# A change to a kernel

A Trainium2 kernel in Tile for eight cores. Each change is traced through the code before it is run; then its result is given, and at the end why.

## The inputs

From the reference program:

~~~python
D_MODEL = 2048
BATCH = 1
SEQ = 128
DEPTH = 1
DEC_BATCH = 1
DEC_SEQ = 512
PAST_LEN = 128
GRID_W = 64
N_HEADS = 8
QK_NOPE_DIM = 128
ROPE_DIM = 64
V_DIM = 128
KV_RANK = 256
ATTN_W = N_HEADS * V_DIM
CONV_W = D_MODEL - ATTN_W
CONV_K = 3
Q_COLS = N_HEADS * (QK_NOPE_DIM + ROPE_DIM)
IN_COLS = Q_COLS + KV_RANK + ROPE_DIM + 3 * CONV_W
D_FF = -(-8 * D_MODEL // (3 * 256)) * 256
Q_BLOCK = 128
ROPE_THETA = 10000.0
EPS = 1e-6
kernel_name = "hybrid_mla_shortconv_diffusion_step"
_drawn_inputs = setup_float32
def setup_float32(seed: int = 0) -> dict:
    key = jax.random.key(0)
    ks = jax.random.split(key, 24)
    f32 = jnp.float32
    def nrm(k, shape, s=1.0):
        return jax.random.normal(k, shape, f32) * s
    def gain(k, shape):
        return 1.0 + 0.05 * jax.random.normal(k, shape, f32)
    return {
        'x_prompt': nrm(ks[0], (BATCH, SEQ, D_MODEL)),
        'x_sample': nrm(ks[1], (DEC_BATCH, DEC_SEQ, D_MODEL)),
        'cache_ckv': nrm(ks[2], (DEC_BATCH, DEPTH, PAST_LEN, KV_RANK)),
        'cache_krope': nrm(ks[3], (DEC_BATCH, DEPTH, PAST_LEN, ROPE_DIM)),
        'c': nrm(ks[4], (DEC_BATCH, D_MODEL)),
        'c_ctx': nrm(ks[5], (D_MODEL,)),
        'w_ada': nrm(ks[6], (DEPTH, D_MODEL, 6 * D_MODEL), 0.5 * D_MODEL ** -0.5),
        'b_ada': nrm(ks[7], (DEPTH, 6 * D_MODEL), 0.02),
        'g_norm1': gain(ks[8], (DEPTH, D_MODEL)),
        'w_in': nrm(ks[9], (DEPTH, D_MODEL, IN_COLS), D_MODEL ** -0.5),
        'g_kv': gain(ks[10], (DEPTH, KV_RANK)),
        'w_uk': nrm(ks[11], (DEPTH, KV_RANK, N_HEADS, QK_NOPE_DIM), KV_RANK ** -0.5),
        'w_uv': nrm(ks[12], (DEPTH, KV_RANK, N_HEADS, V_DIM), KV_RANK ** -0.5),
        'w_conv': nrm(ks[13], (DEPTH, CONV_K, CONV_W), CONV_K ** -0.5),
        'g_attn_out': gain(ks[14], (DEPTH, ATTN_W)),
        'g_conv_out': gain(ks[15], (DEPTH, CONV_W)),
        'w_out': nrm(ks[16], (DEPTH, D_MODEL, D_MODEL), D_MODEL ** -0.5),
        'g_norm2': gain(ks[17], (DEPTH, D_MODEL)),
        'w_gate_up': nrm(ks[18], (DEPTH, D_MODEL, 2 * D_FF), D_MODEL ** -0.5),
        'w_down': nrm(ks[19], (DEPTH, D_FF, D_MODEL), D_FF ** -0.5),
        'g_final': gain(ks[20], (D_MODEL,)),
    }
def setup_float32(seed=0):
    import zlib
    import numpy as np
    out = dict(_drawn_inputs(seed))
    spreads = {}
    factors = {'cache_krope': 3.351, 'g_attn_out': 5.654, 'g_conv_out': 5.62, 'g_norm2': 4.099}
    for name, (base, spread) in spreads.items():
        noise = np.random.default_rng([zlib.crc32(name.encode()), seed]).standard_normal(out[name].shape)
        drawn = base * np.exp(spread * noise) if base else spread * noise
        out[name] = __import__('jax').numpy.asarray(drawn.astype(out[name].dtype))
    for name, factor in factors.items():
        out[name] = (out[name] * factor).astype(out[name].dtype)
    return out
def setup_inputs():
    return {k: jnp.asarray(v).astype(jnp.bfloat16) for k, v in setup_float32(0).items()}
~~~

## The kernel

This version passes the check below. Parts that the changes do not touch are left out, as marked.

~~~python
import numpy as np
import ml_dtypes
from concourse import mybir
import concourse.bass as bass
BF = mybir.dt.bfloat16
F32 = mybir.dt.float32
AF = mybir.ActivationFunctionType
ALU = mybir.AluOpType
AX = mybir.AxisListType
EPS = 1e-6
ALL8 = ("core_a", "core_b", "hbm")
GROUPS = [list(range(8))]
SCALE = float((128 + 64) ** -0.5)
def input_shard_spec():
    return {
        "x_sample": (None, ALL8, None),
        "x_prompt": (None, ALL8, None),
        "g_norm1": (None, ALL8),
        "g_norm2": (None, ALL8),
        "g_attn_out": (None, ALL8),
        "g_conv_out": (None, ALL8),
        "w_conv": (None, None, ALL8),
# ... lines 23 to 27 left out
def _constants():
    bf = ml_dtypes.bfloat16
    ident = np.eye(128, dtype=np.float32)
    rot = np.zeros((128, 3, 64), np.float32)
# ... lines 32 to 38 left out
    wide = np.zeros((128, 48), np.float32)
    for p in range(128):
        wide[p, 16 + p % 16] = 1.0
    selg = np.zeros((128, 2, 128), np.float32)
    for r in range(8):
        for g in range(2):
            selg[r * 2 + g, g, 16 * r:16 * r + 16] = 1.0
    cb = np.concatenate([ident, rot.reshape(128, 192), wide, selg.reshape(128, 256)], axis=1).astype(bf)
    rows = np.repeat(np.arange(8, dtype=np.float32), 64)
    cols = np.tile(np.arange(64, dtype=np.float32), 8)
    inv = (np.float32(10000.0) ** (-np.arange(16, dtype=np.float32) / np.float32(16))).astype(np.float32)
# ... lines 50 to 57 left out
def kernel(tc, ins, outs):
    nc = tc.nc
    PE, ACT, DVE, PL, SP = nc.tensor, nc.scalar, nc.vector, nc.gpsimd, nc.sync
# ... lines 61 to 63 left out
    def dep(inst, after):
        tc.add_manual_dep(inst.ins, after.ins.name,
                          mybir.DependencyInfo(mybir.DependencyClass.Sync, mybir.DependencyReason.DATA),
                          reason="pace")
    with tc.sbuf_pool(name="sb", bufs=1) as pool, \
# ... lines 69 to 71 left out
        def at(name, shape, dt, off):
            return pool.tile(shape, dt, name=name, offset=off)
        def nbytes(shape, dt):
            n = 1
            for s in shape[1:]:
                n *= s
            n *= 4 if dt == F32 else 2
            return (n + 63) // 64 * 64
        class Region:
            def __init__(self, size):
                self.base = top[0]
                self.size = size
                top[0] += size
                self.cur = 0
            def reset(self):
                self.cur = 0
            def __call__(self, name, shape, dt):
                t = at(name, shape, dt, self.base + self.cur)
                self.cur += nbytes(shape, dt)
                assert self.cur <= self.size, (name, self.cur, self.size)
                return t
        def big():
            return psb.tile([128, 1024], F32, name="big")
        def small(shape, dt):
            return pss.tile(shape, dt, name="small")
        R1 = Region(47104)
        R1b = Region(32768)
        R2 = Region(46 * 1024)
        RM = Region(20480)
        RY = Region(20608)
        RP = Region(212800 - top[0])
        cb = RP("cb", [128, 624], BF)
        ident = cb[:, 0:128]
        rotm = cb[:, 128:320].rearrange("p (a d) -> p a d", a=3)
        wide = cb[:, 320:368]
        selg = cb[:, 368:624].rearrange("p (g q) -> p g q", g=2)
        ones_c = RP("ones_c", [128, 1], BF)
        ones_h = RP("ones_h", [8, 128], BF)
        ones_d = RP("ones_d", [8, 128], BF)
        mhalf = RP("mhalf", [128, 1], F32)
        eps_t = RP("eps_t", [128, 1], F32)
        vecT = RP("vecT", [128, 21], F32)
        xr = RP("xr", [128, 2, 8, 80], BF)
        sgc = RP("sgc", [128, 32], F32)
        cT = RP("cT", [128, 2, 16], BF)
        blk = RP("blk", [128, 2, 2, 2], F32)
        modg = RP("modg", [128, 8, 8], F32)
        modT = RP("modT", [128, 3, 2, 2], F32)
        g2row = RP("g2row", [2, 256], BF)
        b2row = RP("b2row", [2, 256], BF)
        g2all = RP("g2all", [16, 256], BF)
        G2 = RP("G2", [128, 2, 256], F32)
        gF = RP("gF", [128, 256], BF)
        gkv = RP("gkv", [80, 256], BF)
        st = RP("st", [128, 64], F32)
        wo = RP("wo", [128, 16, 256], BF)
        x2 = RP("x2", [128, 2, 640], F32)
        X2o = RP("X2o", [128, 5, 256], BF)
        Rn = RP("Rn", [128, 640], F32)
        rowc = RP("rowc", [1, 640], BF)
        rowa = RP("rowa", [1, 640], BF)
        rowy = RP("rowy", [1, 640], BF)
        rg_c = RP("rg_c", [8, 640], BF)
        rg_a = RP("rg_a", [8, 640], BF)
        rg_y = RP("rg_y", [8, 640], BF)
        crow = RP("crow", [32, 128], BF)
        cg = RP("cg", [128, 8, 2, 80], BF)
        yl = [RP(f"yl{m}", [128, 642], BF) for m in range(2)]
        sqt = RP("sqt", [128, 640], BF)
        bias = RP("bias", [128, 8], F32)
# ... lines 142 to 144 left out
        ada1 = [R1(f"ada1_{a}", [128, 16, 256], BF) for a in range(2)]
        x_own = R1("x_own", [80, 2048], BF)
        xhat = R1("xhat", [80, 2048], BF)
        wckv = R1("wckv", [128, 16, 320], BF)
        wq = R1("wq", [128, 16, 256], BF)
        adaX = [ada1[0], ada1[1], at("ada_2", [128, 16, 256], BF, R1.base + 24576), at("ada_5", [128, 16, 256], BF, R1.base + 24576 + 10240)]
        ckT = at("ckT", [128, 2, 640], BF, R1.base + 16384 + 4096)
        hown = R1("hown", [128, 16, 80], BF)
        wcv = [R1b(f"wcv{i}", [128, 16, 128], BF) for i in range(3)]
        hg = [R1b(f"hg{i}", [128, 8, 4, 80], BF) for i in range(4)]
        mc = RM("mc", [128, 8, 640], BF)
# ... lines 156 to 158 left out
        rowsB = R2("rowsB", [7, 128], BF)
# ... lines 160 to 171 left out
        V = R2("V", [128, 6, 128], BF)
# ... lines 173 to 175 left out
        P = [R2(f"P{i}", [128, 640], BF) for i in range(5)]
        PT = R2("PT", [128, 5, 512], BF)
# ... lines 178 to 180 left out
        cvr = R2("cvr", [128, 640], BF)
        cvs = R2("cvs", [128, 640], BF)
# ... lines 183 to 186 left out
        yc = R2("yc", [128, 641], F32)
        pid = SP.partition_id()
        ACT.dma_start(out=x_own[0:64, :], in_=ins["x_sample"][0])
        ACT.dma_start(out=x_own[64:80, :], in_=ins["x_prompt"][0])
        ACT.dma_start(out=cb[:], in_=cb_d[:, :])
        ACT.dma_start(out=crow[0:16, :], in_=ins["c_ctx"].rearrange("(k p) -> k p", p=128))
        ACT.dma_start(out=crow[16:32, :], in_=ins["c"][0].rearrange("(k p) -> k p", p=128))
        ACT.preload_act_table_set("natural_log_exp_and_others")
        PL.memset(eps_t[:], EPS)
        PL.memset(mhalf[:], -0.5)
# ... lines 197 to 202 left out
        def ada_src(a, k0, k1):
            return ins["w_ada"][0, k0 * 128:k1 * 128, bass.ds(pid * 256 + a * 2048, 256)].rearrange("(k p) n -> p k n", p=128)
        GN1, BAD, GN2, GAT, GCV, WCV = 0, 2, 14, 16, 17, 18
# ... lines 206 to 213 left out
        def w_in_src(c0, n, dyn, k0=0, k1=16):
            c = bass.ds(pid * dyn + c0, n) if dyn else slice(c0, c0 + n)
            return ins["w_in"][0, k0 * 128:k1 * 128, c].rearrange("(k p) n -> p k n", p=128)
        def ld_wq(k0, k1):
            return SP.dma_start(out=wq[:, k0:k1, :], in_=w_in_src(0, 256, 192, k0, k1))
        ld_wq(0, 8)
        ld_wq(8, 12)
        def rsq(dst, src, tmp):
            n = src.shape[0]
            ACT.activation(tmp, src, AF.Ln, bias=eps_t[0:n, :])
            ACT.activation(dst, tmp, AF.Exp, scale=-0.5)
        def warm(n, cols=512):
            pw = small([128, 512], F32)
            for _ in range(n):
                PE.matmul(pw[:, 0:cols], lhsT=ident, rhs=cb[:, 0:cols], start=True, stop=True)
# ... lines 229 to 235 left out
        pt = small([128, 32], BF)
# ... lines 237 to 246 left out
        pm = big()
        pmv = pm[:].rearrange("p (m x) -> p m x", m=2)
        def ada_mm(a, h):
            for m in range(2):
                for k in range(8 * h, 8 * h + 8):
                    PE.matmul(pmv[:, m, 2 * a:2 * a + 2], lhsT=ada1[a][:, k, m * 128:(m + 1) * 128], rhs=cT[:, :, k],
                              start=(k == 0), stop=(k == 15))
# ... lines 254 to 260 left out
        pt = small([128, 14], BF)
        PE.transpose(pt[:], rowsA[:], ident[0:14, 0:14])
        DVE.tensor_copy(vecT[:, 0:14], pt[:])
        ada_mm(0, 0)
        ada_mm(0, 1)
        def bcol(a):
            return vecT[:, BAD:BAD + 12].rearrange("p (m a) -> p m a", m=2)[:, :, a].unsqueeze(2).broadcast_to([128, 2, 2])
        DVE.tensor_tensor(blk[:, :, 0, :], pmv[:, :, 2:4], bcol(1), ALU.add)
        DVE.scalar_tensor_tensor(blk[:, :, 0, :], blk[:, :, 0, :], 1.0,
                                 vecT[:, GN1:GN1 + 2].unsqueeze(2).broadcast_to([128, 2, 2]), ALU.add, ALU.mult)
        blk_done = DVE.tensor_tensor(blk[:, :, 1, :], pmv[:, :, 0:2], bcol(0), ALU.add)
        cc_cm = tc.collective(
            replica_groups=GROUPS, sems=16,
            shared_outs=[modg[:]] + [t[:] for t in hg] + [xr[:], cg[:], mc[:], ma[:], rg_c[:], rg_a[:], rg_y[:], g2all[:], X2o[:]]
            + [t[:] for t in yg])
        cc = cc_cm.__enter__()
        sem = iter(cc.sems)
        def send(out, in_, **kw):
            s = next(sem)
            n = cc.remote_dma_broadcast_einops(out, in_, remote_sem=s, **kw)
            cc.wait_inc(s, n, acquire=[out])
        send(modg[:], blk[:].rearrange("p m a g -> p (m a g)"), repeat="R p x -> S p R x")
        mv = modg[:].rearrange("p r (m a g) -> p (r m) a g", m=2, a=2)
        mods = []
        for c in range(4):
            n = 2 if c == 0 else 4
            for g, lo, hi in ((1, 0, 64), (0, 64, 80)):
                k = 4 * c
                hv = hown[:, k:k + n, lo:hi]
                DVE.tensor_tensor(hv, hv, mv[:, k:k + n, 0, g].unsqueeze(2).broadcast_to([128, n, hi - lo]), ALU.mult)
                last = DVE.tensor_tensor(hv, hv, mv[:, k:k + n, 1, g].unsqueeze(2).broadcast_to([128, n, hi - lo]), ALU.add)
                for k in range(4 * c + n, 4 * c + 4):
                    ACT.activation(hown[:, k, lo:hi], hown[:, k, lo:hi], AF.Identity, bias=mv[:, k, 1, g:g + 1], scale=mv[:, k, 0, g:g + 1])
            mods.append(last)
            send(hg[c][:], hown[:, 4 * c:4 * c + 4, :], repeat="R p k t -> S p R k t")
        dep(ld_wq(12, 16), mods[0])
        for h in range(2):
            dep(SP.dma_start(out=wckv[:, 8 * h:8 * h + 8, :], in_=w_in_src(1536, 320, 0, 8 * h, 8 * h + 8)), mods[3])
        for h in range(2):
            PL.tensor_copy(wq[:, 8 * h:8 * h + 8, 192:256], wckv[:, 8 * h:8 * h + 8, 256:320])
        def ld_conv(i, after=None):
            for h in range(2):
                d = SP.dma_start(out=wcv[i][:, 8 * h:8 * h + 8, :], in_=w_in_src(1856 + 1024 * i, 128, 128, 8 * h, 8 * h + 8))
                if after is not None:
                    dep(d, after)
        ld_conv(2)
        SP.dma_start(out=gkv[:], in_=ins["g_kv"][0:1, :].broadcast_to([80, 256]))
        SP.dma_start(out=cos_f[:], in_=cf_d[0:64, 0:1024])
        pt = small([128, 7], BF)
        PE.transpose(pt[:], rowsB[:], ident[0:7, 0:7])
        DVE.tensor_copy(vecT[:, 14:21], pt[:])
        def hs(k, prompt):
            t = hg[k // 4]
            return t[:, :, k % 4, 64:80] if prompt else t[:, :, k % 4, 0:64]
        def step(ps, w, c0, k):
            PE.matmul(ps[:, 0:512], lhsT=w[:, k, c0:c0 + 128], rhs=hs(k, 0), start=(k == 0), stop=(k == 15))
            return PE.matmul(ps[:, 512:640], lhsT=w[:, k, c0:c0 + 128], rhs=hs(k, 1), start=(k == 0), stop=(k == 15))
        def part(ps, w, k0, k1, c0=0):
            for k in range(k0, k1):
                last = step(ps, w, c0, k)
            return last
        warm(10)
        pq, pr = big(), big()
        part(pq, wq, 0, 4)
        warm(1)
        part(pq, wq, 4, 8)
        warm(6)
        part(pq, wq, 8, 12)
        warm(1)
        part(pq, wq, 12, 16)
        warm(4)
        part(pr, wq, 0, 8, 128)
        pr_last = part(pr, wq, 8, 16, 128)
        ACT.copy(qn[:], pq[:, 0:640])
        ACT.copy(tall[:], pr[:, 0:512])
        DVE.tensor_copy(qr[:, 512:640], pr[0:64, 512:640])
        DVE.tensor_copy(krT[:, 640:768], pr[64:128, 512:640])
        ld_conv(1, pr_last)
        SP.dma_start(out=ckc[:], in_=ins["cache_ckv"][0, 0])
        SP.dma_start(out=krc[:], in_=ins["cache_krope"][0, 0])
        SP.dma_start(out=wuk[:], in_=ins["w_uk"][0, :, 0, :].rearrange("(k p) n -> p k n", p=128))
        SP.dma_start(out=wuv[:], in_=ins["w_uv"][0, :, 0, :].rearrange("(k p) n -> p k n", p=128))
# ... lines 343 to 373 left out
        def ld_ada(a, buf, after):
            for h in range(2):
                dep(SP.dma_start(out=adaX[buf][:, 8 * h:8 * h + 8, :], in_=ada_src(a, 8 * h, 8 * h + 8)), after)
        ld_ada(2, 0, u_end)
        ld_ada(4, 1, u_end)
        def scores(i):
            s = big()
            if i < 4:
                q0, segs = i * 128, ((0, 512), (512, 640))
            else:
                q0, segs = 512, ((640, 768),)
            o = segs[0][0]
            for a, b in segs:
                PE.matmul(s[:, a - o:b - o], lhsT=qn[:, q0:q0 + 128], rhs=kT[:, a:b], start=True, stop=False)
                PE.matmul(s[:, a - o:b - o], lhsT=qr[:, q0:q0 + 128], rhs=krT[:, a:b], start=False, stop=True)
            n = segs[-1][1] - o
            c = 8 + 4 * i
            DVE.reduce_max(st[:, c:c + 1], s[:, 0:n], axis=AX.X)
            DVE.tensor_scalar(st[:, c + 1:c + 2], st[:, c:c + 1], -SCALE, None, ALU.mult)
            ACT.activation(P[i][:, 0:n], s[:, 0:n], AF.Exp, bias=st[:, c + 1:c + 2], scale=SCALE, accum_out=st[:, c + 2:c + 3])
            DVE.reciprocal(st[:, c + 3:c + 4], st[:, c + 2:c + 3])
            DVE.tensor_scalar(P[i][:, 0:n], P[i][:, 0:n], st[:, c + 3:c + 4], None, ALU.mult)
        def transp(i):
            if i < 4:
                pp = small([128, 5, 128], BF)
                for t in range(5):
                    PE.transpose(pp[:, t, :], P[i][:, t * 128:(t + 1) * 128], ident)
                ACT.copy(PT[:, :, i * 128:(i + 1) * 128], pp[:])
            else:
                pp = small([128, 128], BF)
                PE.transpose(pp[:], P[4][:, 0:128], ident)
                ACT.copy(PTp[:], pp[:])
# ... lines 406 to 430 left out
        g_end = part(pcg, wcv[1], 10, 16)
        transp(0)
        ld_ada(3, 2, g_mid)
        for h in range(2):
            dep(SP.dma_start(out=wo[:, 8 * h:8 * h + 8, :], in_=ins["w_out"][0, 1024 * h:1024 * h + 1024, :].rearrange("(k p) n -> p k n", p=128)), g_end)
        DVE.tensor_tensor(zp[:, 1:513], pcg[:, 0:512], us[:, 0:512], ALU.mult)
        DVE.tensor_tensor(zp[:, 514:642], pcg[:, 512:640], us[:, 512:640], ALU.mult)
        ACT.activation(yc[:], zp[:, 0:641], AF.Copy, scale=vecT[:, WCV:WCV + 1])
        DVE.scalar_tensor_tensor(yc[:], zp[:, 1:642], vecT[:, WCV + 1:WCV + 2], yc[:], ALU.mult, ALU.add)
        DVE.scalar_tensor_tensor(yc[:], zp[:, 2:643], vecT[:, WCV + 2:WCV + 3], yc[:], ALU.mult, ALU.add)
        def rowsum(row, sqs):
            pw = small([1, 512], F32)
            pw2 = small([1, 128], F32)
            for i, q in enumerate(sqs):
                PE.matmul(pw[:], lhsT=ones_c[:], rhs=q[:, 0:512], start=(i == 0), stop=(i == len(sqs) - 1))
                PE.matmul(pw2[:], lhsT=ones_c[:], rhs=q[:, 512:640], start=(i == 0), stop=(i == len(sqs) - 1))
            ACT.copy(row[:, 0:512], pw[:])
            return ACT.copy(row[:, 512:640], pw2[:])
        def ada_step(pm, n, k):
            for m in range(2):
                PE.matmul(pm[:, 512 * m:512 * m + 2], lhsT=adaX[n][:, k, m * 128:(m + 1) * 128], rhs=cT[:, :, k],
                          start=(k == 0), stop=(k == 15))
        def ada_fin(pm, n, a):
            return DVE.tensor_tensor(modT[:, n, :, :], pm[:].rearrange("p (m x) -> p m x", m=2)[:, :, 0:2], bcol(a), ALU.add)
        scores(2)
        pbg = big()
        part(pbg, wcv[0], 0, 6)
        transp(1)
        scores(3)
        part(pbg, wcv[0], 6, 12)
        transp(2)
        scores(4)
        b_end = part(pbg, wcv[0], 12, 16)
        DVE.tensor_tensor(cvr[:, 0:512], pbg[:, 0:512], yc[:, 0:512], ALU.mult)
        DVE.tensor_tensor(cvr[:, 512:640], pbg[:, 512:640], yc[:, 513:641], ALU.mult)
        cvs_ev = DVE.tensor_scalar(cvs[:], cvr[:], vecT[:, GCV:GCV + 1], None, ALU.mult)
        send(mc[:], cvs[:], repeat="R p t -> S p R t")
        transp(3)
        transp(4)
        pm = big()
        for k in range(16):
            ada_step(pm, 0, k)
        ada_fin(pm, 0, 2)
        ACT.activation(sqt[:], cvr[:], AF.Square)
        po = big()
        for t in range(5):
            PE.matmul(po[:, 0:512], lhsT=V[:, t, :], rhs=PT[:, t, :], start=(t == 0), stop=(t == 4))
        PE.matmul(po[:, 512:640], lhsT=V[:, 5, :], rhs=PTp[:], start=True, stop=True)
        oa_ev = DVE.tensor_scalar(oa[:], po[:, 0:640], vecT[:, GAT:GAT + 1], None, ALU.mult)
        send(ma[:], oa[:], repeat="R p t -> S p R t")
        ACT.activation(cvr[:], po[:, 0:640], AF.Square)
        pm = big()
        for k in range(16):
            ada_step(pm, 1, k)
            if k % 4 == 3:
                warm(1)
        ada_fin(pm, 1, 4)
        DVE.scalar_tensor_tensor(modT[:, 1, :, :], modT[:, 1, :, :], 1.0,
                                 vecT[:, GN2:GN2 + 2].unsqueeze(2).broadcast_to([128, 2, 2]), ALU.add, ALU.mult)
        rowsum(rowc, [sqt])
        send(rg_c[:], rowc[:], repeat="R p t -> S (R p) t")
        rowsum(rowa, [cvr])
        send(rg_a[:], rowa[:], repeat="R p t -> S (R p) t")
        pm = big()
        for k in range(16):
            ada_step(pm, 2, k)
            if k % 4 == 3:
                warm(1)
        ada3_done = ada_fin(pm, 2, 3)
        for m in range(2):
            DVE.tensor_copy(yl[m][:, 640:642], modT[:, 2, m, :])
        pc = small([128, 2, 128], BF)
        for r in range(2):
            PE.transpose(pc[:, r, :], ckT[:, r, 512:640], ident)
        DVE.tensor_copy(cn_out[:], pc[:].rearrange("p r n -> p (r n)"))
        pc = small([128, 64], BF)
        PE.transpose(pc[:], krT[:, 640:768], ident[0:64, 0:64])
        DVE.tensor_copy(kn_out[:], pc[:])
        R2.reset()
        Rb = R2("Rb", [128, 2, 640], F32)
        Tc = R2("Tc", [128, 2, 640], F32)
        Ty = R2("Ty", [128, 2, 640], F32)
        vv = R2("vv", [128, 640], F32)
        x2b = R2("x2b", [128, 2, 640], BF)
        X2t = R2("X2t", [128, 5, 256], BF)
        sqy = [R2(f"sqy{m}", [128, 640], BF) for m in range(2)]
        r2_ffn = R2.cur
        def rstd(dst, rg, ones):
            pb = big()
            PE.matmul(pb[:, 0:512], lhsT=ones[:], rhs=rg[:, 0:512], start=True, stop=True)
            PE.matmul(pb[:, 512:640], lhsT=ones[:], rhs=rg[:, 512:640], start=True, stop=True)
            rsq(dst, pb[:, 0:640], dst)
        def wout(ps, m, src, base, r0=0, r1=8):
            for r in range(r0, r1):
                w = wo[:, base + r, m * 128:(m + 1) * 128]
                PE.matmul(ps[:, 0:512], lhsT=w, rhs=src[:, r, 0:512], start=(r == 0), stop=(r == 7))
                PE.matmul(ps[:, 512:640], lhsT=w, rhs=src[:, r, 512:640], start=(r == 0), stop=(r == 7))
        groups = ((1, 0, 512), (0, 512, 640))
        def seg(ap, g):
            return ap.rearrange("p (r t) -> p r t", r=8)
        GR = [R2(f"GR{i}", [128, 640], F32) for i in range(2)]
        def conv_fin(m, pa):
            DVE.tensor_tensor(vv[:], pa[:, 0:640], Rb[:, 1, :], ALU.mult)
            for g, lo, hi in groups:
                xv = xr[:, m, :, 0:64] if g else xr[:, m, :, 64:80]
                DVE.scalar_tensor_tensor(seg(Tc[:, m, lo:hi], g), seg(vv[:, lo:hi], g), modT[:, 0, m, g:g + 1], xv, ALU.mult, ALU.add)
            for g, lo, hi in groups:
                DVE.tensor_scalar(Ty[:, m, lo:hi], Tc[:, m, lo:hi], modT[:, 1, m, g:g + 1], None, ALU.mult)
        def attn_fin(m, pa):
            DVE.tensor_tensor(vv[:], pa[:, 0:640], GR[1][:], ALU.mult)
            last = DVE.tensor_tensor(yl[m][:, 0:640], vv[:], Ty[:, m, :], ALU.add)
            send(yg[m][:], yl[m][:], repeat="R p t -> S p R t")
            DVE.tensor_tensor(vv[:], pa[:, 0:640], GR[0][:], ALU.mult)
            DVE.tensor_tensor(x2[:, m, :], vv[:], Tc[:, m, :], ALU.add)
            ACT.activation(sqy[m][:], x2[:, m, :], AF.Square)
            ACT.copy(x2b[:, m, :], x2[:, m, :])
            return last
        def gr_mk(m):
            for g, lo, hi in groups:
                ACT.activation(GR[0][:, lo:hi], Rb[:, 0, lo:hi], AF.Copy, scale=modT[:, 0, m, g:g + 1])
            for g, lo, hi in groups:
                ACT.activation(GR[1][:, lo:hi], GR[0][:, lo:hi], AF.Copy, scale=modT[:, 1, m, g:g + 1])
        pa = big()
        wout(pa, 0, mc, 8)
        rstd(Rb[:, 1, :], rg_c, ones_h)
        conv_fin(0, pa)
        warm(4)
        pa = big()
        wout(pa, 0, ma, 0, 0, 2)
        rstd(Rb[:, 0, :], rg_a, ones_h)
# ... lines 561 to 567 left out
        pa = big()
        wout(pa, 1, ma, 0)
        y_last = attn_fin(1, pa)
        warm(4)
        R1.reset()
        R1b.reset()
        guA = R1b("guA", [128, 16, 2, 256], BF)
        ada5 = R1b("ada5", [128, 16, 256], BF)
        wd4 = R1b("wd4", [128, 2048], BF)
        wd5 = R1b("wd5", [64, 2048], BF)
        wd03 = R1("wd03", [128, 4, 2048], BF)
        guB = R1("guB", [128, 16, 960], BF)
        wd = [wd03[:, t, :] for t in range(4)] + [wd4[:], wd5[:]]
        def gu_src(i, c0, n, k0, k1):
            return ins["w_gate_up"][0, k0 * 128:k1 * 128, bass.ds(pid * 704 + i * 5632 + c0, n)].rearrange("(k p) n -> p k n", p=128)
        for i in range(2):
            for h in range(2):
                dep(SP.dma_start(out=guA[:, 8 * h:8 * h + 8, i, :], in_=gu_src(i, 0, 256, 8 * h, 8 * h + 8)), y_first if i else oa_ev)
        SP.dma_start(out=bsel[:], in_=cf_d[:, 1024:1152])
        SP.dma_start(out=gF[:], in_=bass.AP(tensor=ins["g_final"], offset=0, ap=[[256, 8], [0, 16], [1, 256]]))
        SP.dma_start(out=b2row[:], in_=ins["b_ada"][0:1, bass.ds(pid * 256 + 5 * 2048, 256)].broadcast_to([2, 256]))
        SP.dma_start(out=outs[2][0, 0], in_=cn_out[:])
        SP.dma_start(out=outs[3][0, 0], in_=kn_out[:])
        def ld_guB(h, after):
            for i in range(2):
                dep(SP.dma_start(out=guB[:, 4 * h:4 * h + 4, 512 * i:512 * i + 448], in_=gu_src(i, 256, 448, 4 * h, 4 * h + 4)), after)
        RM.reset()
        act = RM("act", [128, 6, 640], BF)
        Sj = [RM(f"Sj{i}", [128, 2048], BF) for i in range(2)]
        tg = [R2(f"tg{i}", [128, 640], F32) for i in range(2)]
        tu = [R2(f"tu{i}", [128, 640], F32) for i in range(2)]
        sg = [R2(f"sg{i}", [128, 640], BF) for i in range(2)]
        def gu_w(kind, k, i):
            if kind == 2:
                return guB[:, k, 384:512]
            if i < 2:
                return guA[:, k, kind, i * 128:(i + 1) * 128]
            return guB[:, k, 512 * kind + (i - 2) * 128:512 * kind + (i - 1) * 128]
        def ffn_mm(ps, kind, i, m):
            for r in range(8):
                k = 2 * r + m
                w = gu_w(kind, k, i)
                s, e = (m == 0 and r == 0), (m == 1 and r == 7)
                PE.matmul(ps[:, 0:512], lhsT=w, rhs=yg[m][:, r, 0:512], start=s, stop=e)
                last = PE.matmul(ps[:, 512:642], lhsT=w, rhs=yg[m][:, r, 512:642], start=s, stop=e)
            return last
        def ffn_out(i, pg, pu, n):
            b = i % 2
            u0 = 128 - n
            DVE.tensor_tensor(tg[b][0:n, :], pg[0:n, 0:640], Rn[0:n, :], ALU.mult)
            DVE.tensor_copy(bias[0:n, 4 * b:4 * b + 2], pg[0:n, 640:642])
            DVE.tensor_copy(bias[0:n, 4 * b + 2:4 * b + 4], pu[u0:128, 640:642])
            for g, lo, hi in groups:
                ACT.activation(sg[b][0:n, lo:hi], tg[b][0:n, lo:hi], AF.Silu, bias=bias[0:n, 4 * b + g:4 * b + g + 1])
            DVE.tensor_tensor(tu[b][0:n, :], pu[u0:128, 0:640], Rn[u0:128, :], ALU.mult)
            for g, lo, hi in groups:
                DVE.scalar_tensor_tensor(act[0:n, i, lo:hi], tu[b][0:n, lo:hi], bias[0:n, 4 * b + 2 + g:4 * b + 3 + g],
                                         sg[b][0:n, lo:hi], ALU.add, ALU.mult)
        def rstd_y():
            for lo, hi in ((0, 512), (512, 640)):
                pb = small([128, hi - lo], F32)
                PE.matmul(pb[:], lhsT=ones_d[:], rhs=rg_y[:, lo:hi], start=True, stop=True)
                ACT.activation(Rn[:, lo:hi], pb[:], AF.Ln, bias=eps_t[:])
            ACT.activation(Rn[:], Rn[:], AF.Exp, scale=-0.5)
            ACT.preload_act_table_set("silu_and_others")
# ... lines 633 to 637 left out
        for h in range(4):
            ld_guB(h, rowy_ev)
        PL.tensor_copy(guB[:, :, 448:512], guB[:, :, 896:960])
        for h in range(2):
            SP.dma_start(out=ada5[:, 8 * h:8 * h + 8, :], in_=ada_src(5, 8 * h, 8 * h + 8))
        ffn_mm(pre[1], 1, 0, 0)
        ffn_mm(pre[0], 0, 0, 1)
        rstd_y()
        ffn_mm(pre[1], 1, 0, 1)
        ffn_out(0, pre[0], pre[1], 128)
        for j in range(5):
            px = small([128, 2, 128], BF)
            for m in range(2):
                PE.transpose(px[:, m, :], x2b[:, m, j * 128:(j + 1) * 128], ident)
            DVE.tensor_copy(X2t[:, j, :], px[:].rearrange("p m n -> p (m n)"))
        send(X2o[:], X2t[:], rearrange="R (S t) j n -> S (R t) j n")
        for i in range(1, 5):
            if i == 1:
                pgs = [pre[2], big()]
                ffn_mm(pgs[0], 0, 1, 1)
            else:
                pgs = [big(), big()]
                for m in range(2):
                    ffn_mm(pgs[0], 0, i, m)
            for m in range(2):
                f_last = ffn_mm(pgs[1], 1, i, m)
            ffn_out(i, pgs[0], pgs[1], 128)
            if i == 1:
                for t in range(6):
                    dep(SP.dma_start(out=wd[t], in_=ins["w_down"][0, t * 128:min(704, (t + 1) * 128), :]), f_last)
            if i == 2:
                pg = small([2, 256], F32)
                for k in range(16):
                    PE.matmul(pg[:], lhsT=cT[:, :, k], rhs=ada5[:, k, :], start=(k == 0), stop=(k == 15))
                DVE.tensor_tensor(g2row[:], pg[:], b2row[:], ALU.add)
                send(g2all[:], g2row[:], repeat="R p n -> S (R p) n")
            if i == 3:
                for g in range(2):
                    pg = small([128, 256], F32)
                    PE.matmul(pg[:], lhsT=selg[0:16, g, :], rhs=g2all[:], start=True, stop=True)
                    ACT.copy(G2[:, g, :], pg[:])
        p5 = big()
        for m in range(2):
            ffn_mm(p5, 2, 5, m)
        ffn_out(5, p5, p5, 64)
        cc_cm.__exit__(None, None, None)
        Gj = [at(f"Gj{j}", [128, 2048], BF, R1b.base + 4096 * j) for j in range(5)]
        Yj = [at(f"Yj{j}", [128, 8, 256], BF, R1.base + 16384 + 4096 * j) for j in range(5)]
        zt = [at(f"zt{i}", [128, 256], F32, R2.base + i * 1024) for i in range(2)]
        zs = [at(f"zs{i}", [128, 256], F32, R2.base + 2048 + i * 1024) for i in range(2)]
        yo = [at(f"yo{i}", [128, 256], BF, R2.base + 4096 + i * 512) for i in range(2)]
        cc_cm = tc.collective(replica_groups=GROUPS, sems=15, shared_outs=[t[:] for t in Gj] + [t[:] for t in Yj])
        cc = cc_cm.__enter__()
        sem = iter(cc.sems)
        def down(j, h):
            pd = big()
            for t in range(6):
                l = act[:, t, j * 128:(j + 1) * 128] if t < 5 else act[0:64, 5, j * 128:(j + 1) * 128]
                for n in range(2):
                    c0 = h * 1024 + n * 512
                    w = wd[t][:, c0:c0 + 512]
                    PE.matmul(pd[:, n * 512:(n + 1) * 512], lhsT=l, rhs=w, start=(t == 0), stop=(t == 5))
            c0 = h * 1024
            ACT.copy(Sj[j % 2][:, c0:c0 + 512], pd[:, 0:512])
            DVE.tensor_copy(Sj[j % 2][:, c0 + 512:c0 + 1024], pd[:, 512:1024])
            send(Gj[j][:, c0:c0 + 1024], Sj[j % 2][:, c0:c0 + 1024], rearrange="R (S t) n -> S (R t) n")
        def fin_a(j):
            b = j % 2
            pz = small([128, 256], F32)
            for b in range(2):
                for q in range(4):
                    c = 2 * q + b
                    PE.matmul(pz[32 * q:32 * q + 32, :], lhsT=wide[:, 16 * (1 - b):16 * (1 - b) + 32], rhs=Gj[j][:, c * 256:(c + 1) * 256],
                              start=(b == 0), stop=(b == 1), tile_position=(0, 32 * q))
            b = j % 2
            g = 1 if j < 4 else 0
            DVE.tensor_tensor(zt[b][:], pz[:], G2[:, g, :], ALU.mult)
            DVE.tensor_tensor(zt[b][:], zt[b][:], X2o[:, j, :], ALU.add)
            ACT.activation(zs[b][:], zt[b][:], AF.Square, accum_out=st[:, 32 + j:33 + j])
        def fin_b(j):
            b = j % 2
            pq = small([128, 1], F32)
            PE.matmul(pq[:], lhsT=bsel[:], rhs=st[:, 32 + j:33 + j], start=True, stop=True)
            DVE.tensor_scalar(st[:, 40 + j:41 + j], pq[:], EPS, None, ALU.add)
            PL.tensor_tensor(st[:, 48 + j:49 + j], st[:, 40 + j:41 + j], mhalf[:], ALU.pow)
            DVE.scalar_tensor_tensor(yo[b][:], zt[b][:], st[:, 48 + j:49 + j], gF[:], ALU.mult, ALU.mult)
            send(Yj[j][:], yo[b][:], repeat="R (c t) n -> S (R t) c n", sizes={"c": 8})
            dst = outs[1][0, j * 128:(j + 1) * 128, :] if j < 4 else outs[0][0]
            SP.dma_start(out=dst, in_=Yj[j][:].rearrange("p c n -> p (c n)"))
# ... lines 727 to 737 left out
~~~

## The check

Each version is built for the chip and then run in the instruction-level simulator with its race detector on. The run must end, and the outputs must be finite and agree with the reference within bounds. A version can fail by a data race, a semaphore race, a deadlock, NaN or inf, wrong values, a read of memory that it has not written, or a refusal by the build. The simulator fills memory that was never written with NaN and refuses most reads of bytes that still belong to an earlier tile. Tile gives a tile its slot at its first write; tiles of one tag take their slots in the order in which the code first writes them, while other ready work may be reordered; a deadlock over slots is found when the kernel is built. The race detector takes semaphore waits and drains, with what follows from them, as order. Queue order serves between TensorE's matmuls and transposes, except in the row-tile case below; on another engine it does not order a compute instruction's write after an earlier compute instruction's read, whatever the distance. It also counts as data races, when nothing orders them, two engines on one PSUM bank and 32-partition quadrant, reads included; two matmuls from different row tiles of one tiling mode into one bank and quadrant; and two Pool instructions in which different Q7 cores both read or both write the same 16 partitions, the cores being counted from each operand's start partition. A wait on an engine's compute instruction covers its earlier compute instructions. Most reads of SBUF or PSUM bytes last written under another tensor's name are refused, padding included.

## Change 1, to the kernel above

~~~diff
--- before.py
+++ after.py
@@ -39,11 +39,12 @@
     wide = np.zeros((128, 48), np.float32)
     for p in range(128):
         wide[p, 16 + p % 16] = 1.0
-    selg = np.zeros((128, 2, 128), np.float32)
+    selg = np.zeros((128, 2, 2, 128), np.float32)
     for r in range(8):
-        for g in range(2):
-            selg[r * 2 + g, g, 16 * r:16 * r + 16] = 1.0
-    cb = np.concatenate([ident, rot.reshape(128, 192), wide, selg.reshape(128, 256)], axis=1).astype(bf)
+        for m in range(2):
+            for g in range(2):
+                selg[r * 4 + m * 2 + g, g, m, 16 * r:16 * r + 16] = 1.0
+    cb = np.concatenate([ident, rot.reshape(128, 192), wide, selg.reshape(128, 512)], axis=1).astype(bf)
     rows = np.repeat(np.arange(8, dtype=np.float32), 64)
     cols = np.tile(np.arange(64, dtype=np.float32), 8)
     inv = (np.float32(10000.0) ** (-np.arange(16, dtype=np.float32) / np.float32(16))).astype(np.float32)
@@ -100,11 +101,11 @@
         RM = Region(20480)
         RY = Region(20608)
         RP = Region(212800 - top[0])
-        cb = RP("cb", [128, 624], BF)
+        cb = RP("cb", [128, 880], BF)
         ident = cb[:, 0:128]
         rotm = cb[:, 128:320].rearrange("p (a d) -> p a d", a=3)
         wide = cb[:, 320:368]
-        selg = cb[:, 368:624].rearrange("p (g q) -> p g q", g=2)
+        selg = cb[:, 368:880].rearrange("p (g m q) -> p g m q", g=2, m=2)
         ones_c = RP("ones_c", [128, 1], BF)
         ones_h = RP("ones_h", [8, 128], BF)
         ones_d = RP("ones_d", [8, 128], BF)
@@ -117,9 +118,9 @@
         blk = RP("blk", [128, 2, 2, 2], F32)
         modg = RP("modg", [128, 8, 8], F32)
         modT = RP("modT", [128, 3, 2, 2], F32)
-        g2row = RP("g2row", [2, 256], BF)
-        b2row = RP("b2row", [2, 256], BF)
-        g2all = RP("g2all", [16, 256], BF)
+        g2c = RP("g2c", [128, 4], BF)
+        g2row = RP("g2row", [4, 128], BF)
+        g2all = RP("g2all", [32, 128], BF)
         G2 = RP("G2", [128, 2, 256], F32)
         gF = RP("gF", [128, 256], BF)
         gkv = RP("gkv", [80, 256], BF)
@@ -147,7 +148,7 @@
         xhat = R1("xhat", [80, 2048], BF)
         wckv = R1("wckv", [128, 16, 320], BF)
         wq = R1("wq", [128, 16, 256], BF)
-        adaX = [ada1[0], ada1[1], at("ada_2", [128, 16, 256], BF, R1.base + 24576), at("ada_5", [128, 16, 256], BF, R1.base + 24576 + 10240)]
+        adaX = [ada1[0], ada1[1], at("ada_2", [128, 16, 256], BF, R1.base + 24576), at("ada_5", [128, 16, 256], BF, R1b.base)]
         ckT = at("ckT", [128, 2, 640], BF, R1.base + 16384 + 4096)
         hown = R1("hown", [128, 16, 80], BF)
         wcv = [R1b(f"wcv{i}", [128, 16, 128], BF) for i in range(3)]
@@ -189,8 +190,8 @@
         ACT.dma_start(out=x_own[0:64, :], in_=ins["x_sample"][0])
         ACT.dma_start(out=x_own[64:80, :], in_=ins["x_prompt"][0])
         ACT.dma_start(out=cb[:], in_=cb_d[:, :])
-        ACT.dma_start(out=crow[0:16, :], in_=ins["c_ctx"].rearrange("(k p) -> k p", p=128))
-        ACT.dma_start(out=crow[16:32, :], in_=ins["c"][0].rearrange("(k p) -> k p", p=128))
+        PL.dma_start(out=crow[0:16, :], in_=ins["c_ctx"].rearrange("(k p) -> k p", p=128))
+        PL.dma_start(out=crow[16:32, :], in_=ins["c"][0].rearrange("(k p) -> k p", p=128))
         ACT.preload_act_table_set("natural_log_exp_and_others")
         PL.memset(eps_t[:], EPS)
         PL.memset(mhalf[:], -0.5)
@@ -263,6 +264,7 @@
         DVE.tensor_copy(vecT[:, 0:14], pt[:])
         ada_mm(0, 0)
         ada_mm(0, 1)
+        warm(16)
         def bcol(a):
             return vecT[:, BAD:BAD + 12].rearrange("p (m a) -> p m a", m=2)[:, :, a].unsqueeze(2).broadcast_to([128, 2, 2])
         DVE.tensor_tensor(blk[:, :, 0, :], pmv[:, :, 2:4], bcol(1), ALU.add)
@@ -283,19 +285,19 @@
         mv = modg[:].rearrange("p r (m a g) -> p (r m) a g", m=2, a=2)
         mods = []
         for c in range(4):
-            n = 2 if c == 0 else 4
+            n = 4
             for g, lo, hi in ((1, 0, 64), (0, 64, 80)):
                 k = 4 * c
                 hv = hown[:, k:k + n, lo:hi]
                 DVE.tensor_tensor(hv, hv, mv[:, k:k + n, 0, g].unsqueeze(2).broadcast_to([128, n, hi - lo]), ALU.mult)
                 last = DVE.tensor_tensor(hv, hv, mv[:, k:k + n, 1, g].unsqueeze(2).broadcast_to([128, n, hi - lo]), ALU.add)
-                for k in range(4 * c + n, 4 * c + 4):
-                    ACT.activation(hown[:, k, lo:hi], hown[:, k, lo:hi], AF.Identity, bias=mv[:, k, 1, g:g + 1], scale=mv[:, k, 0, g:g + 1])
             mods.append(last)
             send(hg[c][:], hown[:, 4 * c:4 * c + 4, :], repeat="R p k t -> S p R k t")
+        def ld_wckv(h, after):
+            dep(SP.dma_start(out=wckv[:, 8 * h:8 * h + 8, :], in_=w_in_src(1536, 320, 0, 8 * h, 8 * h + 8)), after)
+        ld_wckv(0, blk_done)
         dep(ld_wq(12, 16), mods[0])
-        for h in range(2):
-            dep(SP.dma_start(out=wckv[:, 8 * h:8 * h + 8, :], in_=w_in_src(1536, 320, 0, 8 * h, 8 * h + 8)), mods[3])
+        ld_wckv(1, mods[2])
         for h in range(2):
             PL.tensor_copy(wq[:, 8 * h:8 * h + 8, 192:256], wckv[:, 8 * h:8 * h + 8, 256:320])
         def ld_conv(i, after=None):
@@ -306,9 +308,6 @@
         ld_conv(2)
         SP.dma_start(out=gkv[:], in_=ins["g_kv"][0:1, :].broadcast_to([80, 256]))
         SP.dma_start(out=cos_f[:], in_=cf_d[0:64, 0:1024])
-        pt = small([128, 7], BF)
-        PE.transpose(pt[:], rowsB[:], ident[0:7, 0:7])
-        DVE.tensor_copy(vecT[:, 14:21], pt[:])
         def hs(k, prompt):
             t = hg[k // 4]
             return t[:, :, k % 4, 64:80] if prompt else t[:, :, k % 4, 0:64]
@@ -319,18 +318,15 @@
             for k in range(k0, k1):
                 last = step(ps, w, c0, k)
             return last
-        warm(10)
         pq, pr = big(), big()
-        part(pq, wq, 0, 4)
-        warm(1)
-        part(pq, wq, 4, 8)
-        warm(6)
-        part(pq, wq, 8, 12)
-        warm(1)
+        for c in range(3):
+            part(pq, wq, 4 * c, 4 * c + 4)
+            part(pr, wq, 4 * c, 4 * c + 4, 128)
         part(pq, wq, 12, 16)
-        warm(4)
-        part(pr, wq, 0, 8, 128)
-        pr_last = part(pr, wq, 8, 16, 128)
+        pr_last = part(pr, wq, 12, 16, 128)
+        pt = small([128, 7], BF)
+        PE.transpose(pt[:], rowsB[:], ident[0:7, 0:7])
+        DVE.tensor_copy(vecT[:, 14:21], pt[:])
         ACT.copy(qn[:], pq[:, 0:640])
         ACT.copy(tall[:], pr[:, 0:512])
         DVE.tensor_copy(qr[:, 512:640], pr[0:64, 512:640])
@@ -431,8 +427,10 @@
         g_end = part(pcg, wcv[1], 10, 16)
         transp(0)
         ld_ada(3, 2, g_mid)
+        ld_ada5 = lambda: ld_ada(5, 3, g_end)
         for h in range(2):
             dep(SP.dma_start(out=wo[:, 8 * h:8 * h + 8, :], in_=ins["w_out"][0, 1024 * h:1024 * h + 1024, :].rearrange("(k p) n -> p k n", p=128)), g_end)
+        ld_ada5()
         DVE.tensor_tensor(zp[:, 1:513], pcg[:, 0:512], us[:, 0:512], ALU.mult)
         DVE.tensor_tensor(zp[:, 514:642], pcg[:, 512:640], us[:, 512:640], ALU.mult)
         ACT.activation(yc[:], zp[:, 0:641], AF.Copy, scale=vecT[:, WCV:WCV + 1])
@@ -454,23 +452,20 @@
             return DVE.tensor_tensor(modT[:, n, :, :], pm[:].rearrange("p (m x) -> p m x", m=2)[:, :, 0:2], bcol(a), ALU.add)
         scores(2)
         pbg = big()
-        part(pbg, wcv[0], 0, 6)
+        part(pbg, wcv[0], 0, 4)
         transp(1)
         scores(3)
-        part(pbg, wcv[0], 6, 12)
+        part(pbg, wcv[0], 4, 7)
         transp(2)
         scores(4)
-        b_end = part(pbg, wcv[0], 12, 16)
+        b_end = part(pbg, wcv[0], 7, 16)
+        DVE.scalar_tensor_tensor(cvs[:, 0:512], pbg[:, 0:512], vecT[:, GCV:GCV + 1], yc[:, 0:512], ALU.mult, ALU.mult)
+        cvs_ev = DVE.scalar_tensor_tensor(cvs[:, 512:640], pbg[:, 512:640], vecT[:, GCV:GCV + 1], yc[:, 513:641], ALU.mult, ALU.mult)
+        send(mc[:], cvs[:], repeat="R p t -> S p R t")
         DVE.tensor_tensor(cvr[:, 0:512], pbg[:, 0:512], yc[:, 0:512], ALU.mult)
         DVE.tensor_tensor(cvr[:, 512:640], pbg[:, 512:640], yc[:, 513:641], ALU.mult)
-        cvs_ev = DVE.tensor_scalar(cvs[:], cvr[:], vecT[:, GCV:GCV + 1], None, ALU.mult)
-        send(mc[:], cvs[:], repeat="R p t -> S p R t")
         transp(3)
         transp(4)
-        pm = big()
-        for k in range(16):
-            ada_step(pm, 0, k)
-        ada_fin(pm, 0, 2)
         ACT.activation(sqt[:], cvr[:], AF.Square)
         po = big()
         for t in range(5):
@@ -478,27 +473,22 @@
         PE.matmul(po[:, 512:640], lhsT=V[:, 5, :], rhs=PTp[:], start=True, stop=True)
         oa_ev = DVE.tensor_scalar(oa[:], po[:, 0:640], vecT[:, GAT:GAT + 1], None, ALU.mult)
         send(ma[:], oa[:], repeat="R p t -> S p R t")
+        pm = big()
+        for k in range(16):
+            ada_step(pm, 0, k)
+        ada_fin(pm, 0, 2)
+        rowsum(rowc, [sqt])
+        send(rg_c[:], rowc[:], repeat="R p t -> S (R p) t")
         ACT.activation(cvr[:], po[:, 0:640], AF.Square)
+        warm(2)
         pm = big()
         for k in range(16):
             ada_step(pm, 1, k)
-            if k % 4 == 3:
-                warm(1)
         ada_fin(pm, 1, 4)
         DVE.scalar_tensor_tensor(modT[:, 1, :, :], modT[:, 1, :, :], 1.0,
                                  vecT[:, GN2:GN2 + 2].unsqueeze(2).broadcast_to([128, 2, 2]), ALU.add, ALU.mult)
-        rowsum(rowc, [sqt])
-        send(rg_c[:], rowc[:], repeat="R p t -> S (R p) t")
         rowsum(rowa, [cvr])
         send(rg_a[:], rowa[:], repeat="R p t -> S (R p) t")
-        pm = big()
-        for k in range(16):
-            ada_step(pm, 2, k)
-            if k % 4 == 3:
-                warm(1)
-        ada3_done = ada_fin(pm, 2, 3)
-        for m in range(2):
-            DVE.tensor_copy(yl[m][:, 640:642], modT[:, 2, m, :])
         pc = small([128, 2, 128], BF)
         for r in range(2):
             PE.transpose(pc[:, r, :], ckT[:, r, 512:640], ident)
@@ -506,6 +496,7 @@
         pc = small([128, 64], BF)
         PE.transpose(pc[:], krT[:, 640:768], ident[0:64, 0:64])
         DVE.tensor_copy(kn_out[:], pc[:])
+        warm(2)
         R2.reset()
         Rb = R2("Rb", [128, 2, 640], F32)
         Tc = R2("Tc", [128, 2, 640], F32)
@@ -554,7 +545,13 @@
         wout(pa, 0, mc, 8)
         rstd(Rb[:, 1, :], rg_c, ones_h)
         conv_fin(0, pa)
-        warm(4)
+        pm = big()
+        for k in range(16):
+            ada_step(pm, 2, k)
+        ada_fin(pm, 2, 3)
+        for m in range(2):
+            DVE.tensor_copy(yl[m][:, 640:642], modT[:, 2, m, :])
+        warm(1)
         pa = big()
         wout(pa, 0, ma, 0, 0, 2)
         rstd(Rb[:, 0, :], rg_a, ones_h)
@@ -568,16 +565,22 @@
         pa = big()
         wout(pa, 1, ma, 0)
         y_last = attn_fin(1, pa)
-        warm(4)
+        pm = big()
+        for k in range(16):
+            ada_step(pm, 3, k)
+        DVE.tensor_tensor(g2c[:].rearrange("p (m g) -> p m g", m=2), pm[:].rearrange("p (m x) -> p m x", m=2)[:, :, 0:2], bcol(5), ALU.add)
+        pt = small([4, 128], BF)
+        PE.transpose(pt[:], g2c[:], ident)
+        DVE.tensor_copy(g2row[:], pt[:])
+        send(g2all[:], g2row[:], repeat="R p n -> S (R p) n")
         R1.reset()
         R1b.reset()
         guA = R1b("guA", [128, 16, 2, 256], BF)
-        ada5 = R1b("ada5", [128, 16, 256], BF)
         wd4 = R1b("wd4", [128, 2048], BF)
-        wd5 = R1b("wd5", [64, 2048], BF)
+        wd5 = R1b("wd5", [128, 2, 512], BF)
         wd03 = R1("wd03", [128, 4, 2048], BF)
         guB = R1("guB", [128, 16, 960], BF)
-        wd = [wd03[:, t, :] for t in range(4)] + [wd4[:], wd5[:]]
+        wd = [wd03[:, t, :] for t in range(4)] + [wd4[:]]
         def gu_src(i, c0, n, k0, k1):
             return ins["w_gate_up"][0, k0 * 128:k1 * 128, bass.ds(pid * 704 + i * 5632 + c0, n)].rearrange("(k p) n -> p k n", p=128)
         for i in range(2):
@@ -585,7 +588,6 @@
                 dep(SP.dma_start(out=guA[:, 8 * h:8 * h + 8, i, :], in_=gu_src(i, 0, 256, 8 * h, 8 * h + 8)), y_first if i else oa_ev)
         SP.dma_start(out=bsel[:], in_=cf_d[:, 1024:1152])
         SP.dma_start(out=gF[:], in_=bass.AP(tensor=ins["g_final"], offset=0, ap=[[256, 8], [0, 16], [1, 256]]))
-        SP.dma_start(out=b2row[:], in_=ins["b_ada"][0:1, bass.ds(pid * 256 + 5 * 2048, 256)].broadcast_to([2, 256]))
         SP.dma_start(out=outs[2][0, 0], in_=cn_out[:])
         SP.dma_start(out=outs[3][0, 0], in_=kn_out[:])
         def ld_guB(h, after):
@@ -593,7 +595,6 @@
                 dep(SP.dma_start(out=guB[:, 4 * h:4 * h + 4, 512 * i:512 * i + 448], in_=gu_src(i, 256, 448, 4 * h, 4 * h + 4)), after)
         RM.reset()
         act = RM("act", [128, 6, 640], BF)
-        Sj = [RM(f"Sj{i}", [128, 2048], BF) for i in range(2)]
         tg = [R2(f"tg{i}", [128, 640], F32) for i in range(2)]
         tu = [R2(f"tu{i}", [128, 640], F32) for i in range(2)]
         sg = [R2(f"sg{i}", [128, 640], BF) for i in range(2)]
@@ -638,19 +639,16 @@
         for h in range(4):
             ld_guB(h, rowy_ev)
         PL.tensor_copy(guB[:, :, 448:512], guB[:, :, 896:960])
-        for h in range(2):
-            SP.dma_start(out=ada5[:, 8 * h:8 * h + 8, :], in_=ada_src(5, 8 * h, 8 * h + 8))
         ffn_mm(pre[1], 1, 0, 0)
         ffn_mm(pre[0], 0, 0, 1)
         rstd_y()
         ffn_mm(pre[1], 1, 0, 1)
         ffn_out(0, pre[0], pre[1], 128)
-        for j in range(5):
+        def x2o(j):
             px = small([128, 2, 128], BF)
             for m in range(2):
                 PE.transpose(px[:, m, :], x2b[:, m, j * 128:(j + 1) * 128], ident)
             DVE.tensor_copy(X2t[:, j, :], px[:].rearrange("p m n -> p (m n)"))
-        send(X2o[:], X2t[:], rearrange="R (S t) j n -> S (R t) j n")
         for i in range(1, 5):
             if i == 1:
                 pgs = [pre[2], big()]
@@ -659,48 +657,69 @@
                 pgs = [big(), big()]
                 for m in range(2):
                     ffn_mm(pgs[0], 0, i, m)
+            x2o(i - 1)
+            if i == 4:
+                x2o(4)
+                send(X2o[:], X2t[:], rearrange="R (S t) j n -> S (R t) j n")
             for m in range(2):
                 f_last = ffn_mm(pgs[1], 1, i, m)
             ffn_out(i, pgs[0], pgs[1], 128)
             if i == 1:
-                for t in range(6):
-                    dep(SP.dma_start(out=wd[t], in_=ins["w_down"][0, t * 128:min(704, (t + 1) * 128), :]), f_last)
-            if i == 2:
-                pg = small([2, 256], F32)
-                for k in range(16):
-                    PE.matmul(pg[:], lhsT=cT[:, :, k], rhs=ada5[:, k, :], start=(k == 0), stop=(k == 15))
-                DVE.tensor_tensor(g2row[:], pg[:], b2row[:], ALU.add)
-                send(g2all[:], g2row[:], repeat="R p n -> S (R p) n")
+                for t in range(5):
+                    dep(SP.dma_start(out=wd[t], in_=ins["w_down"][0, t * 128:(t + 1) * 128, :]), f_last)
+                for n in range(2):
+                    SP.dma_start(out=wd5[64 * n:64 * n + 64, :, :],
+                                 in_=ins["w_down"][0, 640:704, :].rearrange("p (h n q) -> n p h q", h=2, n=2)[n])
             if i == 3:
                 for g in range(2):
                     pg = small([128, 256], F32)
-                    PE.matmul(pg[:], lhsT=selg[0:16, g, :], rhs=g2all[:], start=True, stop=True)
+                    for m in range(2):
+                        PE.matmul(pg[:, 128 * m:128 * m + 128], lhsT=selg[0:32, g, m, :], rhs=g2all[:], start=True, stop=True)
                     ACT.copy(G2[:, g, :], pg[:])
         p5 = big()
         for m in range(2):
             ffn_mm(p5, 2, 5, m)
         ffn_out(5, p5, p5, 64)
+        DVE.tensor_copy(act[64:128, 5, :], act[0:64, 5, :])
+        ACT.preload_act_table_set("natural_log_exp_and_others")
         cc_cm.__exit__(None, None, None)
         Gj = [at(f"Gj{j}", [128, 2048], BF, R1b.base + 4096 * j) for j in range(5)]
         Yj = [at(f"Yj{j}", [128, 8, 256], BF, R1.base + 16384 + 4096 * j) for j in range(5)]
+        RY.reset()
+        Sj = [RY(f"Sj{j}", [128, 2048], BF) for j in range(5)]
         zt = [at(f"zt{i}", [128, 256], F32, R2.base + i * 1024) for i in range(2)]
         zs = [at(f"zs{i}", [128, 256], F32, R2.base + 2048 + i * 1024) for i in range(2)]
         yo = [at(f"yo{i}", [128, 256], BF, R2.base + 4096 + i * 512) for i in range(2)]
-        cc_cm = tc.collective(replica_groups=GROUPS, sems=15, shared_outs=[t[:] for t in Gj] + [t[:] for t in Yj])
+        cc_cm = tc.collective(replica_groups=GROUPS, sems=16, shared_outs=[t[:] for t in Gj] + [t[:] for t in Yj])
         cc = cc_cm.__enter__()
         sem = iter(cc.sems)
         def down(j, h):
             pd = big()
-            for t in range(6):
-                l = act[:, t, j * 128:(j + 1) * 128] if t < 5 else act[0:64, 5, j * 128:(j + 1) * 128]
+            def pair(first):
                 for n in range(2):
+                    PE.matmul(pd[:, n * 512:(n + 1) * 512], lhsT=act[64 * n:64 * n + 64, 5, j * 128:(j + 1) * 128],
+                              rhs=wd5[64 * n:64 * n + 64, h, :], start=first, stop=not first, tile_position=(64 * n, 0))
+            if j > 0:
+                pair(True)
+            for n in range(2):
+                for t in range(5):
                     c0 = h * 1024 + n * 512
-                    w = wd[t][:, c0:c0 + 512]
-                    PE.matmul(pd[:, n * 512:(n + 1) * 512], lhsT=l, rhs=w, start=(t == 0), stop=(t == 5))
+                    PE.matmul(pd[:, n * 512:(n + 1) * 512], lhsT=act[:, t, j * 128:(j + 1) * 128], rhs=wd[t][:, c0:c0 + 512],
+                              start=(t == 0 and j == 0), stop=(t == 4 and j > 0))
+            if j == 0:
+                pair(False)
             c0 = h * 1024
-            ACT.copy(Sj[j % 2][:, c0:c0 + 512], pd[:, 0:512])
-            DVE.tensor_copy(Sj[j % 2][:, c0 + 512:c0 + 1024], pd[:, 512:1024])
-            send(Gj[j][:, c0:c0 + 1024], Sj[j % 2][:, c0:c0 + 1024], rearrange="R (S t) n -> S (R t) n")
+            S = Sj[j]
+            if (j, h) == (4, 1):
+                for n in range(2):
+                    c = c0 + n * 512
+                    ACT.copy(S[:, c:c + 256], pd[:, n * 512:n * 512 + 256])
+                    DVE.tensor_copy(S[:, c + 256:c + 512], pd[:, n * 512 + 256:n * 512 + 512])
+                    send(Gj[j][:, c:c + 512], S[:, c:c + 512], rearrange="R (S t) n -> S (R t) n")
+            else:
+                ACT.copy(S[:, c0:c0 + 512], pd[:, 0:512])
+                DVE.tensor_copy(S[:, c0 + 512:c0 + 1024], pd[:, 512:1024])
+                send(Gj[j][:, c0:c0 + 1024], S[:, c0:c0 + 1024], rearrange="R (S t) n -> S (R t) n")
         def fin_a(j):
             b = j % 2
             pz = small([128, 256], F32)
@@ -718,8 +737,7 @@
             b = j % 2
             pq = small([128, 1], F32)
             PE.matmul(pq[:], lhsT=bsel[:], rhs=st[:, 32 + j:33 + j], start=True, stop=True)
-            DVE.tensor_scalar(st[:, 40 + j:41 + j], pq[:], EPS, None, ALU.add)
-            PL.tensor_tensor(st[:, 48 + j:49 + j], st[:, 40 + j:41 + j], mhalf[:], ALU.pow)
+            rsq(st[:, 48 + j:49 + j], pq[:], st[:, 40 + j:41 + j])
             DVE.scalar_tensor_tensor(yo[b][:], zt[b][:], st[:, 48 + j:49 + j], gF[:], ALU.mult, ALU.mult)
             send(Yj[j][:], yo[b][:], repeat="R (c t) n -> S (R t) c n", sizes={"c": 8})
             dst = outs[1][0, j * 128:(j + 1) * 128, :] if j < 4 else outs[0][0]
~~~

### Trace

**1. Hunks in order.**
- `selg` becomes [128,2,2,128] and `cb` 880 wide.
- RP: `b2row` goes, `g2c` [128,4] is new, `g2row` is [4,128], `g2all` [32,128].
- `ada_5` moves from `R1.base+34816` to `R1b.base`.
- `crow` loads move to PL; `warm(16)` is added.
- The modulation loop runs all on DVE with `n = 4`; `wckv` loads earlier.
- The `rowsB` transpose moves after `pq`/`pr`.
- `ld_ada(5, 3, g_end)` is new, before the `wcv[0]` matmuls.
- `cvs` comes straight from PSUM; the ada steps move.
- `g2row` is made by matmul and transpose.
- R1b: `ada5` goes, `wd4` and `wd5` shift. `Sj` becomes five tiles in RY.
- `x2o` is spread over the loop; `act[64:128, 5]` is filled by copy.
- `down` gets row-tiled pairs; sems 15→16; `fin_b` uses `rsq`.

**2. Constants and gate 2.** 128+192+48+512 = 880, matching `cb`. `g2c` is viewed `p (m g)`, so transposed row 2m+g holds half m, group g. The send to `S (R p) n` puts it in row 4r+2m+g, exactly where `selg[r * 4 + m * 2 + g, g, m, ...]` has its ones. For r=7, m=1, g=1 that is row 31, inside `selg[0:32]`. The two `pg` matmuls both start in one bank, on disjoint columns. By the Trainium skill's PSUM page, a start clears written-bits and not data, so the first half survives; neither half accumulates afterwards. The bias arrives through `bcol(5)`, already in `vecT`.

**3. RP space.** The change is +512 (cb) +64 (g2c) −256 (g2row) −512 (b2row) −256 (g2all) = −448 bytes. The region shrinks in use.

**4. Early part.** `mv[:, k:k+4, 0, g]` broadcasts to [128,4,64] or [128,4,16], the shape of `hv`. All 16 k are covered by c=0..3. `vecT[:, 14:21]` is now written after `pr_last`; its printed readers (`yc`, `cvs`, GAT, GN2) are later. `pq` and `pr` are separate `big` tiles, so alternating their accumulation does not mix zero regions. `cvs` takes one PSUM input, `yc` from SBUF and a pointer scalar: legal for VectorE.

**5. `ada_5` over `wcv`.** `wcv[i]` takes 16·128·2 = 4096 bytes, so `ada_5` at 0..8192 of R1b lies on `wcv[0]` and `wcv[1]`. `ld_ada5()` is written before `part(pbg, wcv[0], ...)`, and `g_end` covers only `wcv[1]`. Can the DMA overwrite live weights? Tile gives `ada_5` its slot at its first write, and `wcv[0]`'s release depends on all its accessors, `b_end` included. The load therefore waits for `b_end`. No `pbg` matmul needs `ada_5`; its only reader is `ada_step(pm, 3, k)` after `y_last`. There is no cycle. `guA` covers the same bytes and is written after those reads in program order.

**6. Moved ada steps.** `modT[:,0]` and `modT[:,1]` are filled before `conv_fin(0, pa)`. `modT[:,2]` goes to `yl[m][:, 640:642]` before any `wout(pa, 0, ma, ...)`, hence before the `yl` sends. The name `ada3_done` is gone; no printed line uses it, and lines 561–567 are not shown.

**7. First collective's semaphores.** modg 1, hg 4, mc, ma, rg_c, rg_a, yg 2, X2o, g2all make 13; `rg_y`, presumably in the omitted lines, makes 14 of 16. Second collective: `G` sends are 4·2 + 1 + 2 = 11, plus five `Yj` = 16, equal to `sems=16`.

**8. `wd5`.** Row 64n+p, slot [h,q] holds column h·1024+n·512+q of w_down row 640+p. `down` multiplies it into `pd[:, n*512:...]`, the same columns. `ffn_out(5, p5, p5, 64)` writes `act[0:64, 5]`, then the DVE copy writes `act[64:128, 5]`, a true dependency that Tile tracks. Both operands of each pair start at partition 64n.

**9. Row tiles.** n=0 is row tile 0 into bank 0 of `pd`; n=1 is row tile 64 into bank 1. The two never meet in one bank, in any slot of `big`. For j=0, `t == 0` starts each bank and `pair(False)` ends it. For j=1..4, `pair(True)` starts each bank and `t == 4` ends it. The full-height matmuls use another tiling mode and overlap the rows of both pair tiles, so the row-tile clause does not match them.

**10. `Sj` in RY.** Five times 4096 = 20480 ≤ 20608. The earlier holder, `yg`, is last read by `ffn_mm(p5, 2, 5, m)`, before the exit. Each `Sj` half is written by ACT and DVE before its send. For (4,1), each n is written as 256+256 columns and sent as 512.

**11. `Gj` addresses.** `guA` is 16·2·256·2 = 16384 bytes, so `wd4` now sits at 16384..20480 of R1b. `Gj[4]` is at 4096·4 = 16384, exactly `wd4`; before, that place was `ada5`. `wd[4]` is read in every `down`, through (4,1). Can a peer's `Gj[4]` write hit it? As in step 5, `Gj[4]` must wait for `wd4`'s release, which includes the last `down`. Does that last `down` need `Gj[4]` in turn? Its inputs are `act`, `wd` and `wd5`; its `pd` is freed by the copies into `Sj[j]`; and with five `Sj` tiles no copy waits for an earlier send. So no data that `down(4, 1)` needs comes from a send. The order of calls in lines 727–737 is not shown. Under the release rule this costs delay, not a cycle. How the collective's entry acquires its outputs is not printed, so a risk of deadlock or of a refused `wd4` read remains.

**12. Rest of the tail.** `Yj` starts at R1+16384, past `wd03`. `rsq` reads `pq` on ACT with `eps_t`, writes its temporary to column 40+j and its result to 48+j. `x2o(0..4)` all precede the `X2o` send at i=4.

**13. Forecast.** Arithmetic, layouts, counts and row tiles all agree. The riskiest new access is the remote write of `Gj[4]` over `wd4`. It is closed by the slot rule together with `S = Sj[j]`, which leaves the `down` matmuls independent of the sends. A pass is the more likely result, with a deadlock over that slot next.

Verdict before the run: it passes the check (chance of passing: 60 in 100).

### Result

The version deadlocked.

~~~text
concourse.bass_interp.DeadlockException: Deadlock detected!
Tile Gj4_1567 (needed by I-1584, InstRemoteDMABroadcastHostgenTriggerAnt from kernel.py::694) is waiting for a slot of tag 'offset=63488 bytes=4096 bufs=1 align_bytes=32' of pool 'sb' (bufs=1); all of that tag's slots are held by wd4_1067.
If the tiles on a line above must be live at the same time, raise bufs= for their tag or give some of them another tag.
If tiles on the same bytes must be live at the same time, give one of them other bytes, for example with offset= or a larger ring window.
Core 0, ins I-1585, InstRegisterAlu from kernel.py::694 deadlocked waiting for instruction I-1584, InstRemoteDMABroadcastHostgenTriggerAnt from kernel.py::694 to start in instruction I-1585
Core 0, ins I-1601, InstRemoteDMABroadcastHostgenTriggerAnt from kernel.py::282 deadlocked waiting for instruction I-1584, InstRemoteDMABroadcastHostgenTriggerAnt from kernel.py::694 to complete in instruction I-1601
Core 0, ins I-1601, InstRemoteDMABroadcastHostgenTriggerAnt from kernel.py::282 deadlocked waiting for instruction I-1585, InstRegisterAlu from kernel.py::694 to start in instruction I-1601
Core 0, ins I-1602, InstRemoteWaitInc from kernel.py::283 deadlocked waiting for instruction I-1584, InstRemoteDMABroadcastHostgenTriggerAnt from kernel.py::694 to complete in instruction I-1602
Core 0, ins I-1602, InstRemoteWaitInc from kernel.py::283 deadlocked waiting for instruction I-1601, InstRemoteDMABroadcastHostgenTriggerAnt from kernel.py::282 to complete in instruction I-1602
Core 0, ins I-1618, InstRemoteDMABroadcastHostgenTriggerAnt from kernel.py::282 deadlocked waiting for instruction I-1602, InstRemoteWaitInc from kernel.py::283 to start in instruction I-1618
Core 0, ins I-1619, InstRemoteWaitInc from kernel.py::283 deadlocked waiting for instruction I-1584, InstRemoteDMABroadcastHostgenTriggerAnt from kernel.py::694 to complete in instruction I-1619
Core 0, ins I-1619, InstRemoteWaitInc from kernel.py::283 d
~~~

## Why change 1 failed

Another version passed the same check. Against the failing version:

~~~diff
--- before.py
+++ after.py
@@ -576,6 +576,7 @@
         R1.reset()
         R1b.reset()
         guA = R1b("guA", [128, 16, 2, 256], BF)
+        R1b.cur = 24576
         wd4 = R1b("wd4", [128, 2048], BF)
         wd5 = R1b("wd5", [128, 2, 512], BF)
         wd03 = R1("wd03", [128, 4, 2048], BF)
~~~

The message gives the pair: tile `Gj4_1567`, needed by I-1584, waits for a slot held by `wd4_1067`. I-1584 comes from kernel.py::694, which by the hunk headers is the second collective's `cc = cc_cm.__enter__()`; the sends (I-1601, I-1618) come from line 282 and wait for it, I-1618 through I-1602.

The code supplies the overlap. With `ada5` gone from R1b, `guA` fills 16·2·256·2 = 16384 bytes, so `wd4` occupies 16384 to 20480. `Gj[4]` is placed at `R1b.base + 4096 * 4`, the same bytes; 47104 + 16384 = 63488, the offset printed.

The entry claims every tile in `shared_outs`, `Gj[4]` included, before the first send. `wd4` is released only after its last reader, `down(4, 1)`, which is written after that entry. I-1601 waits for I-1584, I-1602 for both, and I-1618 for I-1602. The edge from the blocked collective back to the remaining `down` reads is not in the truncated message; the call order in lines 727–737 is not printed either, so that edge is not identified here.

`R1b.cur = 24576` restores the gap: `wd4` takes 24576 to 28672 and `wd5` ends at 30720, below 32768, while the five `Gj` end at 20480. That is a cure: the two tiles no longer share bytes. The kernel before the change had this gap because `ada5` filled it.

On a chip. The build stops while the instructions are being ordered, so no program exists and nothing reaches a chip.

The trace in hindsight. Step 11 computed the exact overlap, "exactly `wd4`", then closed it with "Under the release rule this costs delay, not a cycle." It treated the claim on `Gj[4]` as something that could be deferred until the weights were finished, and assumed that all remaining `down` work could be ordered ahead of it. The deadlock shows that it could not, and the printed order shows which claim and reads met: `tc.collective(... shared_outs=[t[:] for t in Gj] ...)` and its `__enter__()` precede the definition of `down`, so one instruction claims all ten tiles while `wd4` still has every read ahead of it. Every send, and every `fin_a` that reads a `Gj`, lies behind that claim.

The comparison with step 5 misled: there the old tile's last readers are written before the new tile's reads and need nothing from them. Step 13 then called the overlap "closed by the slot rule", although step 11 had left deadlock open. Step 7 also undercounted the first collective: `shared_outs` lists `xr` and `cg` too, whose sends are presumably in omitted lines, so one send per listed tile makes 16 of 16 and not 14. That leaves no spare semaphore but still fits `sems=16`. The recounted sizes and the second collective's total of 16 hold.

To carry over. When a removed tile shifts later ones in a region, recompute their bytes against tiles placed at fixed offsets there. A collective's `shared_outs` should be checked as claimed at its entry, against every tile still read after it.
